# A change to a kernel

A Trainium2 kernel in raw Bass. Each change is traced through the code before it is run; then its result is given, and at the end why.

## The inputs

From the reference program:

~~~python
D_MODEL = 1024
BATCH = 1
SEQ = 2048
DEPTH = 1
F32 = jnp.float32
EPS = 1e-6
N_MEM = 256
D_MIX = D_MODEL
D_A = D_MIX // 4
D_B = D_MIX // 4
D_C = D_MIX // 4
D_D = D_MIX - D_A - D_B - D_C
HG_HEADS = 4
HG_DK = D_A // HG_HEADS
HG_DV = D_A // HG_HEADS
HG_CHUNK = 64
LRU_BLOCKS = 4
LRU_BW = D_B // LRU_BLOCKS
LRU_CONV = 4
LRU_C = 8.0
S5_GROUP = 16
S5_GROUPS = D_C // S5_GROUP
S5_STATE = 64
RW_HEADS = 4
RW_HD = D_D // RW_HEADS
RW_DECAY_LORA = 32
RW_A_LORA = 32
RW_G_LORA = 64
RW_LN_EPS = 64e-5
P_D = 3 * D_D + RW_DECAY_LORA + RW_A_LORA + RW_G_LORA
XA_HEADS = 4
XA_HD = D_MODEL // XA_HEADS
D_FF = 2816
FFN_CONV = 3
IN_SIZES = (D_A, D_A, D_A, D_A, D_B, D_B, D_C, P_D)
P_IN = sum(IN_SIZES)
IN_SPLITS = tuple(int(v) for v in np.cumsum(IN_SIZES)[:-1])
RW_SPLITS = tuple(int(v) for v in np.cumsum((D_D, D_D, D_D, RW_DECAY_LORA, RW_A_LORA, RW_G_LORA))[:-1])
kernel_name = 'hymba_style_hgrn2_rglru_s5_rwkv7_hybrid'
~~~

The reference program's inputs, by name, type and shape:

~~~text
x: float32 [1, 2048, 1024]
mem: float32 [1, 256, 1024]
lb_param: float32 [1, 256]
mix_norm: float32 [1, 1024]
w_in: float32 [1, 1024, 2688]
w_out: float32 [1, 1024, 1024]
hg_norm: float32 [1, 256]
lru_conv_w: float32 [1, 4, 256]
lru_conv_b: float32 [1, 256]
lru_wa: float32 [1, 4, 64, 64]
lru_ba: float32 [1, 4, 64]
lru_wx: float32 [1, 4, 64, 64]
lru_bx: float32 [1, 4, 64]
lru_lam: float32 [1, 4, 64]
lru_norm: float32 [1, 256]
s5_a_re: float32 [1, 16, 64]
s5_a_im: float32 [1, 16, 64]
s5_log_dt: float32 [1, 16]
s5_b_re: float32 [1, 16, 64, 16]
s5_b_im: float32 [1, 16, 64, 16]
s5_c_re: float32 [1, 16, 16, 64]
s5_c_im: float32 [1, 16, 16, 64]
s5_d: float32 [1, 256]
s5_w_glu: float32 [1, 256, 256]
s5_b_glu: float32 [1, 256]
s5_norm: float32 [1, 256]
rw_mu: float32 [1, 896]
rw_w0: float32 [1, 256]
rw_w_up: float32 [1, 32, 256]
rw_a0: float32 [1, 256]
rw_a_up: float32 [1, 32, 256]
rw_g_up: float32 [1, 64, 256]
rw_k_k: float32 [1, 256]
rw_k_a: float32 [1, 256]
rw_r_k: float32 [1, 4, 64]
rw_ln_g: float32 [1, 256]
rw_ln_b: float32 [1, 256]
xa_norm: float32 [1, 1024]
xa_mem_norm: float32 [1, 1024]
xa_wq: float32 [1, 1024, 1024]
xa_wkv: float32 [1, 1024, 2048]
xa_wo: float32 [1, 1024, 1024]
ffn_norm: float32 [1, 1024]
ffn_w_up: float32 [1, 1024, 5632]
ffn_conv_w: float32 [1, 3, 5632]
ffn_conv_b: float32 [1, 5632]
ffn_w_down: float32 [1, 2816, 1024]
final_norm: float32 [1024]
~~~

## The kernel

This version passes the check below. Parts that the changes do not touch are left out, as marked.

~~~python
from contextlib import ExitStack
import concourse.bass as bass
import numpy as np
from concourse import mybir
F32 = mybir.dt.float32
F32R = mybir.dt.float32r
I32 = mybir.dt.int32
ALU = mybir.AluOpType
ACT = mybir.ActivationFunctionType
AX_X = mybir.AxisListType.X
P = 128
SEQ, D_MODEL, N_MEM = 2048, 1024, 256
KT = D_MODEL // P
G2 = 2
TB = 512
NB = SEQ // TB
TC = 128
NCH = SEQ // TC
CB = TB // TC
EPS = 1e-6
RW_LN_EPS = 64e-5
LRU_C = 8.0
# ... lines 23 to 29 left out
FEATURES = (("lat", 20), ("k", 16), ("k", 17), ("r", 14), ("r", 15), ("v", 18), ("v", 19), ("bx", 10), ("bx", 11),
            ("by", 8), ("by", 9), ("f", 2), ("f", 3), ("q", 0), ("q", 1), ("g", 6), ("g", 7),
            ("a_v", 4), ("a_v", 5), ("c_u", 12), ("c_u", 13))
NF = len(FEATURES)
# ... lines 34 to 36 left out
class Signal:
    def __init__(self, sem, n=1, unit=1, seed=0):
        self.sem, self.n, self.unit, self.seed = sem, n, unit, seed
    def at(self, p, k=None, back=0):
        k = self.n if k is None else k + 1
        return self.sem, p * (self.n * self.unit) + ((self.seed - back) * self.n + k) * self.unit
    def seed_by(self, engine):
        engine.sem_inc(self.sem, self.seed * self.n * self.unit)
class Own:
    def __init__(self, engine, sem, p=0, n=0):
        self.engine, self.sem, self.p, self.n, self.k = engine, sem, p, n, 0
    def done(self, instruction, signal=None, k=0):
        if signal is None:
            instruction.then_inc(self.sem, 1)
            self.k += 1
            self.engine.wait_ge(self.sem, self.p * self.n + self.k)
        else:
            instruction.then_inc(signal.sem, 1)
            self.engine.wait_ge(*signal.at(self.p, k))
    def check(self):
        assert self.k == self.n, f"{self.k} instructions of its own in a pass, {self.n} were said"
def load_constants(nc, ctx, mixers, D):
    def sb(name, shape, dt=F32):
        return ctx.enter_context(nc.sbuf_tensor(name, shape, dt))
    def sem(name):
        return ctx.enter_context(nc.semaphore(name))
    n_prm = D["prm"].shape[1]
    prm = sb("prm_sb", [P, n_prm])
    cst = sb("cst", [P, 3 * P + TB])
    derived = sb("derived", [P, 8 * G2])
    masks = mixers.enter_context(nc.sbuf_tensor("masks_sb", [P, 2 * P + len(LEVELS) * HD], F32))
    lora = mixers.enter_context(nc.sbuf_tensor("lora_sb", [P, 6, P], F32))
    lru_w = mixers.enter_context(nc.sbuf_tensor("lru_w_sb", [P, 4, P], F32))
# ... lines 70 to 76 stand in the diff
        return prm[:, where[name] + t:where[name] + t + 1]
    def cols(name, n):
        return prm[:, where[name]:where[name] + n]
    def col_at(name, t):
        return prm[:, bass.ds(where[name] + t, 1)]
    C["col"], C["cols"], C["col_at"] = col, cols, col_at
# ... lines 83 to 116 stand in the diff
        def sb(name, shape, dt=F32):
            return mem.enter_context(nc.sbuf_tensor(name, shape, dt))
        def bank(name, shape):
            return mem.enter_context(nc.psum_tensor(name, shape, F32))
        def sig(name, n=1, unit=1, seed=0):
            return Signal(nc.alloc_semaphore(name), n, unit, seed)
# ... lines 123 to 129 stand in the diff
        z = sb("z", [P, Z_TILES, 1 + TB])
        z_last = sb("z_last", [P, 1])
        bx = sb("bx", [P, G2, LRU_TAPS - 1 + TB])
        T = {n: sb("t_" + n, [P, G2, TB]) for n in (
# ... lines 134 to 145 stand in the diff
        col, ident, headones, ones = C["col"], C["ident"], C["headones"], C["ones"]
# ... lines 147 to 157 stand in the diff
        z_mixed, lat_act, k_sq, ss_root, rk_ready = (sig("z_mixed", Z_TILES), sig("lat_act"), sig("k_sq", G2),
# ... lines 159 to 165 left out
        r_stored = sig("r_stored", G2, 16, 1)
# ... lines 167 to 188 stand in the diff
                    for a, name in enumerate(names):
                        for t in range(G2 if name != "r" else 0):
                            src = T["h" if name == "yb" else name][:, t]
# ... lines 192 to 194 left out
            def store(results):
                for out, src in results:
                    sp.dma_start(out, src).then_inc(stored.sem, 16)
            def store_last(p):
                at = bass.ds(p * CB, CB)
                def features(part, name, src):
                    for t in range(G2):
                        sp.dma_start(D[part][at, :, (SCAN if part == "scan" else LATE).index(name), t].rearrange("c p n -> p c n"),
                                     src[:, t].rearrange("p (c n) -> p c n", c=CB)).then_inc(stored.sem, 16)
                def tokens(name, src):
                    sp.dma_start(D[name][at].rearrange("c p n -> p c n"), src).then_inc(stored.sem, 16)
# ... lines 206 to 212 left out
                sp.wait_ge(*vaux_out.at(p, 3))
# ... lines 214 to 220 left out
                sp.wait_ge(*vaux_out.at(p, 5))
# ... lines 222 to 227 left out
                tokens("cu", tok[:, :, G2 * P:])
# ... lines 229 to 245 stand in the diff
                        sp.wait_ge(*z_mixed.at(p, 4))
                        sp.sem_inc(s1_hold, 1)
                        for t in range(G2):
                            out = D["scan"][bass.ds(p * CB, CB), :, SCAN.index("r"), t].rearrange("c p n -> p c n")
# ... lines 250 to 259 stand in the diff
        def late_tile(m):
            return T["a" if m < G2 else "f"][:, m % G2]
        @block.gpsimd
        def _(pool):
            def run(p, has_next):
# ... lines 265 to 284 stand in the diff
                    pe.matmul(aux_a[:, m % 2], lhs, rhs, start=True, stop=True).then_inc(aux_done.sem, 1)
                def dve_bank_free(m):
# ... lines 287 to 292 stand in the diff
                    if n in (9, 10):
# ... lines 294 to 306 left out
                    if n in (16, 17):
                        t = n - 16
                        dve_bank_free(4 + t)
# ... lines 310 to 322 stand in the diff
                        mm = pe.transpose(aux_a[:, m % 2, j * P:(j + 1) * P], late_tile(m)[:, j * P:(j + 1) * P], ident)
                    mm.then_inc(aux_done.sem, 1)
                for n in range(NF):
                    pe.wait_ge(*(proj_out.at(p, n - 3) if n >= 3 else proj_out.at(p, NF - 3 + n, back=1)))
                    pe.wait_ge(*w_split.at(p, n))
                    for k in range(KT):
                        if n == 0:
                            pe.wait_ge(*hn_ready.at(p, k))
                        at = slice(k * P, (k + 1) * P)
# ... lines 332 to 361 stand in the diff
            def norm_root(p):
                act.wait_ge(*ms_ready.at(p))
                act.activation(rstd[:], mean_sq[:], ACT.Sqrt).then_inc(root.sem, 1)
            ACT_OWN = 6
            def run(p, has_next):
                own = Own(act, act_own, p, ACT_OWN)
                act.wait_ge(*dve_end.at(p, back=1))
                act.wait_ge(*vaux_done.at(p, back=1))
# ... lines 370 to 375 stand in the diff
                    act.wait_ge(*aux_done.at(p, m))
                    own.done(act.activation(dst, aux_a[:, m % 2], func, bias=bias), aux_out, m)
                def root_b():
                    act.wait_ge(*vaux_out.at(p, 6))
# ... lines 380 to 397 left out
                for t in range(G2):
# ... lines 399 to 416 stand in the diff
                for t in range(G2):
                    act.activation(T["k"][:, t], T["k"][:, t], ACT.Copy, scale=C["one_minus_lb"][:, t:t + 1])
# ... lines 419 to 421 left out
                own.done(act.activation(T["ag"][:], T["ag"][:], ACT.Exp, scale=-1.0))
                for t in range(G2):
# ... lines 424 to 435 stand in the diff
                for t in range(G2):
# ... lines 437 to 439 left out
                for m in range(2 * G2):
                    if m + 1 < 2 * G2:
                        take(TOK + m + 1, late_tile(m + 1))
                    if m == (2 if has_next else 0):
                        act.wait_ge(*out_b.at(p))
# ... lines 445 to 453 stand in the diff
                        root_b()
# ... lines 455 to 470 stand in the diff
            start.done(dve.memset(h_last[:], 0.0))
# ... lines 472 to 491 stand in the diff
# ... lines 492 to 499 left out
                for t in range(G2):
                    dve.wait_ge(*proj_out.at(p, 7 + t))
                    xc = T["xc"][:, t]
                    last = LRU_TAPS - 1
# ... lines 504 to 510 left out
                for t in range(G2):
# ... lines 512 to 519 stand in the diff
                for t in range(G2):
# ... lines 521 to 526 left out
                    own.done(dve.tensor_scalar(T["a"][:, t], T["a"][:, t], col("rw_k_a", t), C["one_minus_ka"][:, t:t + 1],
                                               ALU.mult, ALU.add))
# ... lines 529 to 536 stand in the diff
# ... lines 537 to 541 left out
                for t in range(G2):
                    own.done(dve.scalar_tensor_tensor(T["e"][:, t], T["f"][:, t], 0.0, T["e"][:, t], ALU.min, ALU.subtract))
                dve.wait_ge(*lb_log.at(p))
# ... lines 545 to 550 stand in the diff
                    dve.wait_ge(*th_ready.at(p, t))
                    own.done(dve.tensor_tensor(T["inv"][:, t], T["decay"][:, t], T["decay"][:, t], ALU.mult))
                    own.done(dve.scalar_tensor_tensor(T["gr"][:, t], T["inv"][:, t], 1.0, T["gr"][:, t], ALU.add, ALU.mult),
                             om_ready, t)
                    own.done(dve.tensor_tensor(T["xc"][:, t], T["xc"][:, t], T["gi"][:, t], ALU.mult))
                for t in range(G2):
# ... lines 557 to 562 stand in the diff
                    own.done(dve.tensor_tensor_scan(T["h"][:, t], T["decay"][:, t], T["xc"][:, t], h_last[:, t:t + 1],
# ... lines 564 to 567 left out
                for t in range(G2):
                    dve.wait_ge(*proj_out.at(p, 15 + t))
# ... lines 570 to 576 stand in the diff
                own.done(dve.reciprocal(T["inv"][:, 0], T["inv"][:, 0]))
                for t in range(G2):
# ... lines 579 to 588 stand in the diff
    def sb(name, shape):
        return ctx.enter_context(nc.sbuf_tensor(name, shape, F32))
# ... lines 591 to 606 left out
def s5_first_powers(dve, me, S5, loaded, dt_done, decay_arg, angle, sines):
    v, raw, re, im, L = S5["v"], S5["raw"], S5["re"], S5["im"], S5_BLOCK
    ts, stt, tt = dve.tensor_scalar, dve.scalar_tensor_tensor, dve.tensor_tensor
    for x in (S5["b_pad"][:], S5["c_pad"][:, :, 0:L - 1], re[:, 0], im[:, 0]):
        last = dve.memset(x, 0.0)
    me.done(last)
    me.done(dve.memset(re[:, 0], 1.0))
    dve.wait_ge(*loaded.at(0, 1))
# ... lines 615 to 669 left out
def scan_chunks(nc, ctx, D, C, S5):
    with ExitStack() as mem:
        def sb(name, shape, dt=F32):
            return mem.enter_context(nc.sbuf_tensor(name, shape, dt))
        def bank(name, shape):
            return mem.enter_context(nc.psum_tensor(name, shape, F32))
        def sig(name, n=1, unit=1, seed=0):
            return Signal(nc.alloc_semaphore(name), n, unit, seed)
# ... lines 678 to 718 left out
        ident, level_mask, pair_mask = C["ident"], C["level_mask"], C["pair_mask"]
# ... lines 720 to 722 left out
        loaded = [sig(f"loaded{u}", 2, 16) for u in range(2)]
# ... lines 724 to 741 left out
        own = {n: sig("s2_own_" + n).sem for n in ("dve_a", "dve_b", "start", "s5", "s5_act")}
        s5_loaded, s5_tables, u_in = sig("s5_loaded", 2, 16), sig("s5_tables", 3, 16), sig("u_in", 1, 16)
        decay_arg, dt_done, angle, sines = sig("decay_arg"), sig("dt_done"), sig("angle"), sig("sines")
        block = mem.enter_context(nc.Block())
# ... lines 746 to 759 left out
        def _(sp):
            for s in stored:
                s.seed_by(sp)
            def load(p, u):
                at = bass.ds(p, 1)
                for dst, src in ((feats[u][:], D["scan"][at, :, 0:len(SCAN) - 1]), (cs[u][:, :, 1:], D["scan"][at, :, len(SCAN) - 1])):
                    names = " ".join("bcd"[:len(src.shape) - 2])
                    sp.dma_start(dst, src.rearrange(f"a p {names} -> (a p) {names}")).then_inc(loaded[u].sem, 16)
            def load_v(p, u):
                at = bass.ds(p, 1)
                for dst, src in ((va[u][:], D["va"][at]), (vd[u][:], D["vd"][at])):
                    sp.dma_start(dst, src.rearrange("a p b -> (a p) b")).then_inc(v_loaded[u].sem, 16)
            def run(i, k, u, steps, has_b):
                if steps > 0:
                    sp.wait_ge(*out_done.at(i + 1, back=2))
                    load_v(i + 1, 1 - u)
                if steps > 2:
                    sp.wait_ge(*raw_used.at(i + 1))
                    load(i + 3, 1 - u)
                if has_b:
                    sp.wait_ge(*oy_out.at(i))
                    sp.dma_start(D["oy"][bass.ds(i, 1)].rearrange("a p k t n -> (a p) k t n"), oy[u][:]).then_inc(stored[u].sem, 16)
# ... lines 782 to 787 left out
            src = D["cu"].rearrange("c n x -> (c n x)").rearrange("(h s m) -> s h m", h=2, s=P)
# ... lines 789 to 793 left out
        def _(pool):
# ... lines 795 to 798 left out
            def prepare(p, k, u):
                pool.wait_ge(*loaded[u].at(k))
                q, kk, cum = feats[u][:, Q], feats[u][:, K], feats[u][:, CUM]
                for part in PARTS:
                    for m in part:
# ... lines 804 to 807 left out
                        last = pool.tensor_tensor(x1, c1, middle, ALU.subtract)
# ... lines 809 to 817 left out
            def run(i, k, u, steps, has_b):
                if steps > 0:
                    n = i + 1
                    pool.wait_ge(*low_out.at(n))
                    pool.wait_ge(*inv_out.at(n - 1)) if has_b else None
                    for m in range(NI):
                        pool.tensor_tensor(off[:, m], low[:], heads(level_mask[:, m + 1:m + 2], HD), ALU.mult).then_inc(off_ready.sem, 1)
                if steps > 1:
                    if has_b:
                        pool.wait_ge(*scored_a.at(i, 1))
                    prepare(i + 2, k + 1, u)
# ... lines 829 to 1072 left out
            def blocks():
                return ((j, rows(j)) for j in range(2))
# ... lines 1075 to 1259 left out
        def sb(name, shape, dt=F32):
            return mem.enter_context(nc.sbuf_tensor(name, shape, dt))
        def sig(name, n=1, unit=1, seed=0):
            return Signal(nc.alloc_semaphore(name), n, unit, seed)
# ... lines 1264 to 1285 left out
        ident, ones, col = C["ident"], C["ones"], C["col"]
        loaded = sig("s5_late_loaded", 2, 16)
# ... lines 1288 to 1298 left out
        own_v = sig("s5_dve_own").sem
        block = mem.enter_context(nc.Block())
        @block.sync
        def _(sp):
            for dst, src in ((corner, "s5_corner"), (w_glu, "s5_glu")):
                sp.dma_start(dst[:], D[src]).then_inc(loaded.sem, 16)
            for b in range(NB):
                sp.wait_ge(*yc_ready.at(0, b))
                for t in range(G2):
                    sp.dma_start(D["late"][b * CB:(b + 1) * CB, :, len(LATE) - 1, t].rearrange("c p n -> p c n"),
                                 yt[:, t, b * TB:(b + 1) * TB].rearrange("p (c n) -> p c n", c=CB)).then_inc(stored.sem, 16)
            sp.wait_ge(*stored.at(0))
# ... lines 1311 to 1472 left out
        def sb(name, shape, dt=F32):
            return mem.enter_context(nc.sbuf_tensor(name, shape, dt))
        def sig(name, n=1, unit=1, seed=0):
            return Signal(nc.alloc_semaphore(name), n, unit, seed)
# ... lines 1477 to 1480 left out
        w = [sb(f"w_out_{n}", [P, KT, D_MODEL], F32R) for n in ("high", "low")]
        x_t = [sb(f"m_x{u}", [P, D_MODEL]) for u in range(2)]
# ... lines 1483 to 1485 left out
        mix = [[sb(f"mix_{n}{u}", [P, KT, TC], F32R) for n in ("high", "low")] for u in range(2)]
# ... lines 1487 to 1490 left out
        headones, col = C["headones"], C["col"]
        w_in = [sig(f"w_out_in{j}", 1, 16) for j in range(PIECES)]
        w_high, w_split = sig("w_out_high", PIECES), sig("w_out_split", PIECES)
        loaded = [sig(f"m_loaded{u}", 3, 16) for u in range(2)]
# ... lines 1495 to 1500 left out
        block = mem.enter_context(nc.Block())
# ... lines 1502 to 1519 left out
            def load_x(p, u):
                sp.dma_start(x_t[u][:], D["x"][bass.ds(p * TC, TC)]).then_inc(x_loaded[u].sem, 16)
# ... lines 1522 to 1579 left out
        def _(pool):
            def finish(p, u):
                pool.wait_ge(*S["rstd"].at(p))
                o = whole[u][:, 0:G2]
                Own(pool, own_pool, p, 1).done(pool.tensor_tensor(o, oy[u][:, 0], head_var[:, 0], ALU.mult))
                pool.tensor_tensor(o, o, late[u][:, AG], ALU.mult).then_inc(S["o_mixed"].sem, 1)
            def parts(p, i, u, has_before, has_next, has_after):
                if has_next:
                    finish(p + 1, 1 - u)
            tiles(nc.gpsimd.Fori, parts, lambda: finish(0, 0))
# ... lines 1590 to 1600 left out
            def high(p, u):
                act.wait_ge(*S["y_mixed"].at(p))
                act.wait_ge(*S["o_mixed"].at(p))
                act.wait_ge(*S["w_done"].at(p, back=2))
                act.activation(mix[u][0][:], whole[u][:], ACT.Copy).then_inc(S["mix_high"].sem, 1)
# ... lines 1606 to 1679 left out
        def sb(name, shape, dt=F32):
            return mem.enter_context(nc.sbuf_tensor(name, shape, dt))
        def sig(name, n=1, unit=1, seed=0):
            return Signal(nc.alloc_semaphore(name), n, unit, seed)
# ... lines 1684 to 1687 left out
        key_w = [sb(f"key_w_{n}", [P, KT, XA_HEADS * N_MEM], F32R) for n in ("high", "low")]
        val_w = [sb(f"val_w_{n}", [P, XA_HEADS * MT, D_MODEL], F32R) for n in ("high", "low")]
        ident, col, cols = C["ident"], C["col"], C["cols"]
# ... lines 1691 to 1718 left out
                def _(sp):
                    sp.dma_start(m_t[:], D["mem"].rearrange("(j p) n -> p j n", p=P)).then_inc(m_in.sem, 16)
                    for n in range(NT):
                        if n >= NW:
                            sp.wait_ge(*multiplied(n - NW))
                        if n < KVT:
                            src = D["wkv"][n]
                        elif n < KVT + KT:
                            src = D["wq_t"][n - KVT]
                        else:
                            src = D["wo"][n - KVT - KT]
                        sp.dma_start(ring[:, n % NW], src).then_inc(w_in[n % NW].sem, 16)
# ... lines 1731 to 1818 left out
        x_t = [sb(f"s3_x{u}", [P, D_MODEL]) for u in range(NX)]
# ... lines 1820 to 1822 left out
        hn_t = [sb(f"hn_t_{n}", [P, KT, TC], F32R) for n in ("high", "low")]
# ... lines 1824 to 1827 left out
        prob_t = [sb(f"prob_t_{n}", [P, XA_HEADS * MT, TC], F32R) for n in ("high", "low")]
# ... lines 1829 to 1840 left out
        own = {n: sig("s3_own_" + n).sem for n in ("dve_soft", "dve_n1", "dve_n2", "dve_hn", "sp_hold")}
        block = mem.enter_context(nc.Block())
# ... lines 1843 to 1855 left out
            def load_x(i, c):
                sp.dma_start(buffer(c)[:], D["h1"][bass.ds((NX * i + c) * TC, TC)]).then_inc(x_loaded[c % NX].sem, 16)
# ... lines 1858 to 1932 left out
            def squares(c, ms, ss):
                act.activation(s3_junk[:], buffer(c)[:], ACT.Square, accum_out=ms[:]).then_inc(S[ss].sem, 1)
# ... lines 1935 to 2039 left out
def gated_mlp(nc, ctx, D, C):
    with ExitStack() as mem:
        def sb(name, shape, dt=F32):
            return mem.enter_context(nc.sbuf_tensor(name, shape, dt))
        def sem(name):
            return nc.alloc_semaphore(name)
# ... lines 2046 to 2065 left out
        sumsq, rms = sb("ffn_sumsq", [P, CB]), sb("ffn_rms", [P, CB])
# ... lines 2067 to 2079 left out
        def bank(name, s):
            return ps[:, (len(PRODUCTS) * s + PRODUCTS.index(name)) % NPS]
# ... lines 2082 to 2092 left out
        loaded = [sem(f"ffn_loaded{u}") for u in range(RING)]
        beside = sems("ffn_beside", ("b21", "b22"))
        down_high, down_split, down_used = sem("down_high"), sem("down_split"), sem("down_used")
        summed, added, squared, ms_ready, root_ready, inv_ready, scaled = (sem("ffn_" + n) for n in (
            "summed", "added", "squared", "ms_ready", "root_ready", "inv_ready", "scaled"))
# ... lines 2098 to 2138 left out
        gain, junk = region("p1")[:, 0:D_MODEL], region("p1")[:, D_MODEL:2 * D_MODEL]
        block = mem.enter_context(nc.Block())
        @block.sync
        def _(sp):
            def load_w(s):
                u = load_at["w", s][0]
                sp.dma_start(ring[:, u, 0:2 * D_MODEL].rearrange("p (g n) -> p g n", g=2), D["w_up"][s % FF_T])\
                  .then_inc(loaded[u], 16)
# ... lines 2147 to 2401 left out
        def _(dve):
# ... lines 2403 to 2496 left out
                dve.scalar_tensor_tensor(gate[:, s % 2], rows(s % 2, 0)[:, 1:1 + GT], C["col"]("ffn_conv_w1", s % FF_T),
                                         gate[:, s % 2], ALU.mult, ALU.add).then_inc(gate_one, 1)
            def gate_tap_two(s):
                dve.wait_ge(gate_one, s + 1)
                dve.scalar_tensor_tensor(gate[:, s % 2], rows(s % 2, 0)[:, 0:GT], C["col"]("ffn_conv_w0", s % FF_T),
                                         gate[:, s % 2], ALU.mult, ALU.add).then_inc(gate_two, 1)
# ... lines 2503 to 2505 left out
                dve.scalar_tensor_tensor(value(n), at[:, VAL + 1:SLOT - 1], C["col"]("ffn_conv_w1", f), value(n),
                                         ALU.mult, ALU.add).then_inc(value_one, 1)
                dve.wait_ge(value_one, n + 1)
                dve.scalar_tensor_tensor(value(n), at[:, VAL:SLOT - 2], C["col"]("ffn_conv_w0", f), value(n),
                                         ALU.mult, ALU.add).then_inc(value_two, 1)
# ... lines 2511 to 2536 left out
            for s in range(SETS):
                g, j = divmod(s, FF_T)
                more, turn = s + 1 < SETS, g + 1 < GROUPS and j == FF_T - 1
# ... lines 2540 to 2600 left out
            def mean(b, t, n):
                dve.wait_ge(squared, b * CB + t + n)
                dve.tensor_scalar(rms[:, t:t + n], sumsq[:, t:t + n], 1.0 / D_MODEL, EPS, ALU.mult, ALU.add).then_inc(ms_ready, n)
# ... lines 2604 to 2606 left out
            def scale(b, t):
# ... lines 2608 to 2628 left out
            dve.wait_ge(h2_in[(NB - 1) % 2], 16 * ((NB - 1) // 2 + 1))
# ... lines 2630 to 2657 left out
    at, n = {}, 0
    for name, a in parts.items():
        at[name] = n
        n += a.shape[1]
    return np.ascontiguousarray(np.concatenate(list(parts.values()), 1)), at
def constants():
# ... lines 2664 to 2666 left out
    cst = np.concatenate([np.eye(P), heads, np.ones((P, P)), reset], 1).astype(np.float32)
# ... lines 2668 to 2672 left out
def lay_out(i):
# ... lines 2674 to 2679 stand in the diff
    lora = np.zeros((P, 6, P), np.float32)
# ... lines 2681 to 2683 left out
    lru_w = np.zeros((P, 4, P), np.float32)
# ... lines 2685 to 2714 left out
def build(nc, D):
    with ExitStack() as ctx:
        with ExitStack() as mixers:
            C = load_constants(nc, ctx, mixers, D)
# ... lines 2719 to 2733 left out
    D = {n: nc.dram_tensor("in_" + n, a.shape, F32, kind="ExternalInput").ap() for n, a in arrays.items()}
    D["prm_at"] = prm_at
    for n, shape in SCRATCH.items():
        D[n] = nc.dram_tensor("scratch_" + n, shape, F32, kind="Internal").ap()
# ... lines 2738 to 2741 left out
~~~

## The check

Each version is built for the chip and then run in the instruction-level simulator with its race detector on. The run must end, and the outputs must be finite and agree with the reference within bounds. A version can fail by a data race, a semaphore race, a deadlock, NaN or inf, wrong values, a read of memory that it has not written, or a refusal by the build. The simulator fills memory that was never written with NaN and refuses most reads of bytes that still belong to an earlier tile. The race detector takes semaphore waits and drains, with what follows from them, as order. Queue order serves between TensorE's matmuls and transposes, except in the row-tile case below; on another engine it does not order a compute instruction's write after an earlier compute instruction's read, whatever the distance. It also counts as data races, when nothing orders them, two engines on one PSUM bank and 32-partition quadrant, reads included; two matmuls from different row tiles of one tiling mode into one bank and quadrant; and two Pool instructions in which different Q7 cores both read or both write the same 16 partitions, the cores being counted from each operand's start partition. A wait on an engine's compute instruction covers its earlier compute instructions. Most reads of SBUF or PSUM bytes last written under another tensor's name are refused, padding included.

## Change 1, to the kernel above

~~~diff
--- before.py
+++ after.py
@@ -70,7 +70,8 @@
     C = {"prm": prm, "ident": cst[:, 0:P], "headones": cst[:, P:2 * P], "ones": cst[:, 2 * P:3 * P], "reset": cst[:, 3 * P:],
          "pair_mask": masks[:, 0:2 * P].rearrange("p (m n) -> p m n", m=2),
          "level_mask": masks[:, 2 * P:].rearrange("p (m n) -> p m n", n=HD),
-         "lora": lora, "lru_w": lru_w, "loaded": sem("constants_loaded"), "loaded_n": 5 * 16,
+         "lora": lora, "lru_w": lru_w, "loaded": sem("constants_loaded"), "loaded_n": 3 * 16,
+         "first_loaded": sem("constants_first"), "first_loaded_n": 2 * 16,
          "prepared": sem("constants_prepared")}
     where = D["prm_at"]
     def col(name, t=0):
@@ -83,34 +84,33 @@
     d = [derived[:, G2 * i:G2 * (i + 1)] for i in range(8)]
     C["log_a"], C["neg_log_a"], C["one_minus_lb"], C["lb"], C["one_minus_ka"], C["zero"] = d[0], d[1], d[2], d[3], d[4], d[7]
     own_a, own_v = sem("prep_act_own"), sem("prep_dve_own")
-    with nc.Block() as block:
-        @block.sync
-        def _(sp):
-            for dst, src in ((prm[:], D["prm"]), (cst[:], D["cst"]), (masks[:], D["masks"]), (lora[:], D["lora"]),
-                             (lru_w[:], D["lru_w"])):
-                sp.dma_start(dst, src).then_inc(C["loaded"], 16)
-        @block.scalar
-        def _(act):
-            own = Own(act, own_a)
-            act.wait_ge(C["loaded"], C["loaded_n"])
-            own.done(act.activation(d[5], cols("lru_lam", G2), ACT.Abs))
-            own.done(act.activation(d[5], d[5], ACT.Exp, scale=-1.0))
-            own.done(act.activation(d[5], d[5], ACT.Ln, bias=1.0))
-        @block.vector
-        def _(dve):
-            own = Own(dve, own_v)
-            dve.wait_ge(C["loaded"], C["loaded_n"])
-            own.done(dve.memset(d[7], 0.0))
-            own.done(dve.tensor_scalar(d[6], cols("lru_lam", G2), -1.0, 0.0, ALU.mult, ALU.max))
-            dve.wait_ge(own_a, 3)
-            own.done(dve.tensor_tensor(d[6], d[6], d[5], ALU.add))
-            own.done(dve.tensor_scalar(d[0], d[6], -LRU_C, None, ALU.mult))
-            own.done(dve.tensor_scalar(d[1], d[6], LRU_C, None, ALU.mult))
-            own.done(dve.tensor_tensor(d[3], cols("lb_param", G2), cols("lb_param", G2), ALU.subtract))
-            own.done(dve.tensor_scalar(d[3], d[3], 0.0, None, ALU.max))
-            own.done(dve.tensor_scalar(d[2], d[3], -1.0, 1.0, ALU.mult, ALU.add))
-            own.done(dve.tensor_scalar(d[4], cols("rw_k_a", G2), -1.0, 1.0, ALU.mult, ALU.add))
-            dve.memset(d[7], 0.0).then_inc(C["prepared"], 1)
+    def load_first(sp):
+        for dst, src in ((cst[:], D["cst"]), (prm[:], D["prm"])):
+            sp.dma_start(dst, src).then_inc(C["first_loaded"], 16)
+    def load_rest(sp):
+        for dst, src in ((lora[:], D["lora"]), (lru_w[:], D["lru_w"]), (masks[:], D["masks"])):
+            sp.dma_start(dst, src).then_inc(C["loaded"], 16)
+    def prepare_on_act(act):
+        own = Own(act, own_a)
+        act.wait_ge(C["first_loaded"], C["first_loaded_n"])
+        own.done(act.activation(d[5], cols("lru_lam", G2), ACT.Abs))
+        own.done(act.activation(d[5], d[5], ACT.Exp, scale=-1.0))
+        own.done(act.activation(d[5], d[5], ACT.Ln, bias=1.0))
+    def prepare_on_dve(dve):
+        own = Own(dve, own_v)
+        dve.wait_ge(C["first_loaded"], C["first_loaded_n"])
+        own.done(dve.memset(d[7], 0.0))
+        own.done(dve.tensor_scalar(d[6], cols("lru_lam", G2), -1.0, 0.0, ALU.mult, ALU.max))
+        own.done(dve.tensor_tensor(d[3], cols("lb_param", G2), cols("lb_param", G2), ALU.subtract))
+        own.done(dve.tensor_scalar(d[3], d[3], 0.0, None, ALU.max))
+        own.done(dve.tensor_scalar(d[2], d[3], -1.0, 1.0, ALU.mult, ALU.add))
+        own.done(dve.tensor_scalar(d[4], cols("rw_k_a", G2), -1.0, 1.0, ALU.mult, ALU.add))
+        dve.wait_ge(own_a, 3)
+        own.done(dve.tensor_tensor(d[6], d[6], d[5], ALU.add))
+        own.done(dve.tensor_scalar(d[0], d[6], -LRU_C, None, ALU.mult))
+        own.done(dve.tensor_scalar(d[1], d[6], LRU_C, None, ALU.mult))
+        dve.memset(d[7], 0.0).then_inc(C["prepared"], 1)
+    C["load_first"], C["load_rest"], C["prepare_on_act"], C["prepare_on_dve"] = load_first, load_rest, prepare_on_act, prepare_on_dve
     return C
 def project_and_prepare(nc, ctx, D, C):
     with ExitStack() as mem:
@@ -123,7 +123,9 @@
         WR = 3
         w_ring = sb("w_ring", [P, WR, D_MODEL])
         w_high, w_low = (sb("w_" + n, [P, WR, D_MODEL], F32R) for n in ("high", "low"))
-        x_t = sb("x_t", [P, CB, D_MODEL])
+        x_tok = sb("x_tok", [P, D_MODEL])
+        x_turned = sb("x_turned", [P, KT, TB])
+        diag = sb("rstd_diag", [P, 2, P])
         hn = [sb(f"hn_{n}", [P, KT, TB], F32R) for n in ("high", "low")]
         mean_sq = sb("mean_sq", [P, CB])
         rstd = sb("rstd", [P, CB])
@@ -134,12 +136,12 @@
             "by", "f", "q", "ag", "e", "k", "csig", "a", "kk", "b", "kp", "dg", "bonus", "sq", "inv",
             "xc", "gr", "gi", "decay")}
         T["cum"], T["h"] = T["e"], T["gi"]
-        junk = T["f"][:].rearrange("p t n -> p (t n)")
+        first_tok = [T[n][:].rearrange("p t n -> p (t n)") for n in ("xc", "gr", "gi", "decay")]
         dz = T["inv"][:, 0]
         tok = sb("tok", [P, CB, 2 * G2 * P])
         v_tok = sb("v_tok", [P, CB, G2 * P])
         h_last = sb("h_last", [P, G2])
-        turn = bank("turn", [P, 2, TB])
+        rstd_wide = bank("rstd_wide", [P, TB])
         proj = bank("proj", [P, 3, TB])
         aux_a = bank("aux_a", [P, 2, TB])
         aux_v = bank("aux_v", [P, TB])
@@ -147,11 +149,13 @@
         chunk_start = C["reset"]
         TOK = NF - 2 * G2
         NA = 10 + 2 * G2
-        x_in = sig("x_in", 1, 16)
+        x_in, first_x_in = sig("x_in", CB, 16), [sig(f"first_x_in{j}", 1, 16) for j in range(CB)]
+        xt_in = [sig(f"xt_in{k}", 1, 16) for k in range(KT)]
         w_high_ready, w_split = sig("w_high_ready", NF), sig("w_split", NF)
         w_in = [sig(f"w_in{s}", len(range(s, NF, WR)), 16) for s in range(WR)]
-        sumsq, ms_ready, root, xn_ready = sig("sumsq"), sig("ms_ready"), sig("root"), sig("xn_ready")
-        turned, hn_ready = sig("turned", KT), sig("hn_ready", KT)
+        sumsq, ms_ready, root = sig("sumsq", CB), sig("ms_ready"), sig("root")
+        diag_ready, wide_ready, x_normed = sig("diag_ready", CB), sig("wide_ready", CB), sig("x_normed", KT)
+        hn_free, hn_high, hn_ready = sig("hn_free", KT), sig("hn_high", KT), sig("hn_ready", KT)
         proj_done, proj_out = sig("proj_done", NF, 1, 1), sig("proj_out", NF, 1, 1)
         aux_done, aux_out = sig("aux_done", NA), sig("aux_out", NA, 1, 1)
         vaux_done, vaux_out = sig("vaux_done", 7, 1, 1), sig("vaux_out", 7, 1, 1)
@@ -167,22 +171,32 @@
         dve_end = sig("dve_end", 1, 1, 1)
         stored = sig("stored", (len(SCAN) + 3) * G2 + 3, 16, 1)
         dve_own, act_own = sig("s1_dve_own").sem, sig("s1_act_own").sem
-        norm_dve, norm_act, gain_dve = (sig(n).sem for n in ("norm_dve_own", "norm_act_own", "gain_dve_own"))
+        norm_dve = sig("norm_dve_own").sem
         s1_hold = sig("s1_hold").sem
         block = mem.enter_context(nc.Block())
-        def blocks(fori, run):
-            with fori(0, NB - 1) as p:
-                run(p, True)
-            run(NB - 1, False)
+        def blocks(run):
+            for p in range(NB):
+                run(p, p < NB - 1)
+        def x_tile(p, j):
+            return x_tok[:] if p else first_tok[j]
         @block.sync
         def _(sp):
-            def load_x(p):
-                sp.dma_start(x_t[:], D["x"][bass.ds(p * TB, TB)].rearrange("(j p) n -> p j n", p=P)).then_inc(x_in.sem, 16)
+            def load_x(p, j):
+                done = x_in if p else first_x_in[j]
+                sp.dma_start(x_tile(p, j), D["x"][p * TB + j * P:p * TB + (j + 1) * P]).then_inc(done.sem, 16)
+            def load_x_turned(p):
+                for k in range(KT):
+                    sp.dma_start(x_turned[:, k], D["x_t"][k, :, p * TB:(p + 1) * TB]).then_inc(xt_in[k].sem, 16)
             def load_w(n):
                 sp.dma_start(w_ring[:, n % WR], D["w_feat"][n].rearrange("p k n -> p (k n)")).then_inc(w_in[n % WR].sem, 16)
-            load_x(0)
-            for n in range(WR):
-                load_w(n)
+            for j in range(CB):
+                load_x(0, j)
+            C["load_first"](sp)
+            load_w(0)
+            load_x_turned(0)
+            load_w(1)
+            C["load_rest"](sp)
+            load_w(2)
             def results(p):
                 at = bass.ds(p * CB, CB)
                 for part, names in (("scan", SCAN), ("late", LATE[:4])):
@@ -229,17 +243,20 @@
                 sp.wait_ge(*dve_end.at(p))
                 features("late", "yb", T["h"])
             def run(p, has_next, has_before=True):
+                if has_next:
+                    load_x(p + 1, 0)
+                    sp.wait_ge(*hn_ready.at(p))
+                    load_x_turned(p + 1)
                 if has_before:
                     sp.wait_ge(*dve_end.at(p - 1))
-                    sp.sem_inc(s1_hold, 1)
                     left = list(results(p - 1))
-                if has_next:
-                    sp.wait_ge(*turned.at(p))
-                    sp.sem_inc(s1_hold, 1)
-                    load_x(p + 1)
                 for n in range(WR, NF + (WR if has_next else 0)):
                     sp.wait_ge(*proj_done.at(p, n - WR))
                     load_w(n % NF)
+                    if has_next and n in (12, 15, 17):
+                        j = (12, 15, 17).index(n)
+                        sp.wait_ge(*sumsq.at(p + 1, j))
+                        load_x(p + 1, j + 1)
                     if has_before and n < WR + 5:
                         store(left[(n - WR) * 5:(n - WR + 1) * 5])
                     if n == 9:
@@ -250,10 +267,8 @@
                             sp.dma_start(out, z[:, 3 + t, 1:].rearrange("p (c n) -> p c n", c=CB)).then_inc(r_stored.sem, 16)
             r_stored.seed_by(sp)
             stored.seed_by(sp)
-            run(0, True, False)
-            with nc.sync.Fori(1, NB - 1) as p:
-                run(p, True)
-            run(NB - 1, False)
+            for p in range(NB):
+                run(p, p < NB - 1, p > 0)
             store_last(NB - 1)
             sp.wait_ge(*stored.at(NB - 1))
             sp.wait_ge(*r_stored.at(NB - 1))
@@ -265,20 +280,19 @@
                 for n in range(NF):
                     pool.wait_ge(*w_high_ready.at(p, n))
                     pool.tensor_tensor(w_low[:, n % WR], w_ring[:, n % WR], w_high[:, n % WR], ALU.subtract).then_inc(w_split.sem, 1)
-            blocks(nc.gpsimd.Fori, run)
+            blocks(run)
         @block.tensor
         def _(pe):
             for s in (proj_done, vaux_done):
                 s.seed_by(pe)
-            pe.wait_ge(C["loaded"], C["loaded_n"])
-            def turn_block(p):
-                pe.wait_ge(*xn_ready.at(p))
-                for k in range(KT):
-                    if k >= 2:
-                        pe.wait_ge(*hn_ready.at(p, k - 2))
-                    for j in range(CB):
-                        mm = pe.transpose(turn[:, k % 2, j * P:(j + 1) * P], x_t[:, j, k * P:(k + 1) * P], ident)
-                    mm.then_inc(turned.sem, 1)
+            pe.wait_ge(C["first_loaded"], C["first_loaded_n"])
+            def spread_rstd(p):
+                if p:
+                    pe.wait_ge(*x_normed.at(p - 1))
+                for j in range(CB):
+                    pe.wait_ge(*diag_ready.at(p, j))
+                    pe.matmul(rstd_wide[:, j * P:(j + 1) * P], ones, diag[:, j % 2], start=True, stop=True)\
+                      .then_inc(wide_ready.sem, 1)
             def run(p, has_next):
                 def for_act(m, lhs, rhs):
                     pe.wait_ge(*(aux_out.at(p, m - 2) if m >= 2 else aux_out.at(p, m + NA - 2, back=1)))
@@ -287,6 +301,7 @@
                     pe.wait_ge(*(vaux_out.at(p, m - 1) if m else vaux_out.at(p, back=1)))
                 def small_products(n):
                     if n == 6:
+                        pe.wait_ge(C["loaded"], C["loaded_n"])
                         pe.wait_ge(*lat_act.at(p))
                         for m in range(6):
                             for_act(m, C["lora"][:, m], z[:, 0, 1:])
@@ -310,13 +325,13 @@
                         for j in range(CB):
                             mm = pe.transpose(aux_v[:, j * P:(j + 1) * P], z[:, 5 + t, 1 + j * P:1 + (j + 1) * P], ident)
                         mm.then_inc(vaux_done.sem, 1)
-                def sum_of_squares_b():
+                def sum_of_squares_b(p):
                     pe.wait_ge(*out_b_sq.at(p))
-                    dve_bank_free(6)
+                    pe.wait_ge(*vaux_out.at(p, 5))
                     for t in range(G2):
                         mm = pe.matmul(aux_v[:], ones, T["sq"][:, t], start=t == 0, stop=t == G2 - 1)
                     mm.then_inc(vaux_done.sem, 1)
-                def with_tokens_across(m):
+                def with_tokens_across(m, p):
                     pe.wait_ge(*proj_out.at(p, TOK + m))
                     pe.wait_ge(*aux_out.at(p, 10 + m - 2))
                     for j in range(CB):
@@ -332,30 +347,40 @@
                         for i, (lhs, rhs) in enumerate(((w_high[:, n % WR, at], hn[0]), (w_high[:, n % WR, at], hn[1]),
                                                         (w_low[:, n % WR, at], hn[0]))):
                             mm = pe.matmul(proj[:, n % 3], lhs, rhs[:, k], start=k == i == 0, stop=k == KT - 1 and i == 2)
+                        if n == NF - 1 and has_next and k < KT - 1:
+                            mm.then_inc(hn_free.sem, 1)
                     mm.then_inc(proj_done.sem, 1)
                     small_products(n)
+                    if n == 17 and has_next:
+                        spread_rstd(p + 1)
+                    if n == 0 and p:
+                        with_tokens_across(2 * G2 - 1, p - 1)
+                        sum_of_squares_b(p - 1)
                     if n == NF - 2 and not has_next:
-                        sum_of_squares_b()
+                        sum_of_squares_b(p)
                     if n > TOK:
-                        with_tokens_across(n - 1 - TOK)
-                with_tokens_across(2 * G2 - 1)
-                if has_next:
-                    turn_block(p + 1)
-                    sum_of_squares_b()
-            turn_block(0)
-            blocks(nc.tensor.Fori, run)
+                        with_tokens_across(n - 1 - TOK, p)
+                if not has_next:
+                    with_tokens_across(2 * G2 - 1, p)
+            spread_rstd(0)
+            blocks(run)
         @block.scalar
         def _(act):
             for s in (proj_out, aux_out):
                 s.seed_by(act)
-            act.wait_ge(C["prepared"], 1)
-            def squares(p):
-                own = Own(act, norm_act, p, CB - 1)
-                act.wait_ge(*x_in.at(p))
-                for j in range(CB):
-                    own.done(act.activation(junk, x_t[:, j], ACT.Square, accum_out=mean_sq[:, j:j + 1]),
-                             *((sumsq,) if j == CB - 1 else ()))
-                own.check()
+            def squares(p, j):
+                act.wait_ge(*(x_in.at(p - 1, j) if p else first_x_in[j].at(0)))
+                act.activation(x_tile(p, j), x_tile(p, j), ACT.Square, accum_out=mean_sq[:, j:j + 1]).then_inc(sumsq.sem, 1)
+            def high_tokens(p):
+                for k in range(KT):
+                    act.wait_ge(*x_normed.at(p, k))
+                    if p:
+                        act.wait_ge(*free_at(p, k))
+                    act.activation(hn[0][:, k], x_turned[:, k], ACT.Copy).then_inc(hn_high.sem, 1)
+            def free_at(p, k):
+                if k == KT - 1:
+                    return proj_done.at(p - 1, NF - 1)
+                return hn_free.sem, (p - 1) * (KT - 1) + k + 1
             def high(p, n):
                 act.wait_ge(*w_in[n % WR].at(p, n // WR))
                 act.activation(w_high[:, n % WR], w_ring[:, n % WR], ACT.Copy).then_inc(w_high_ready.sem, 1)
@@ -370,6 +395,10 @@
                 def take(n, dst, func=ACT.Copy):
                     if n + 2 < NF:
                         high(p, n + 2)
+                    elif has_next:
+                        high(p + 1, n + 2 - NF)
+                    if n == NF - 1 and has_next:
+                        high_tokens(p + 1)
                     act.wait_ge(*proj_done.at(p, n))
                     own.done(act.activation(dst, proj[:, n % 3], func), proj_out, n)
                 def take_small(m, dst, func, bias=0.0):
@@ -399,18 +428,20 @@
                     act.wait_ge(*z_mixed.at(p, 1 + t))
                     own.done(act.activation(T["sq"][:, t], z[:, 1 + t, 1:], ACT.Square, scale=col("rw_k_k", t)), k_sq, t)
                 if has_next:
-                    squares(p + 1)
+                    squares(p + 1, 0)
                 for t in range(G2):
                     take(9 + t, T["by"][:, t], ACT.Gelu_apprx_tanh)
                 act.wait_ge(*vaux_out.at(p, 1))
                 own.done(act.activation(T["inv"][:], T["inv"][:], ACT.Sqrt), ss_root)
-                if has_next:
-                    norm_root(p + 1)
                 for m in range(2 * G2):
                     take_small(6 + m, T["gr" if m < G2 else "gi"][:, m % G2], ACT.Sigmoid,
                                col("lru_ba" if m < G2 else "lru_bx", m % G2))
+                if has_next:
+                    squares(p + 1, 1)
                 for t in range(G2):
                     take(11 + t, T["f"][:, t])
+                if has_next:
+                    squares(p + 1, 2)
                 for t in range(G2):
                     take(13 + t, T["q"][:, t], ACT.Silu)
                 own.done(act.activation(T["k"][:], T["f"][:], ACT.Sigmoid, scale=-1.0))
@@ -424,12 +455,16 @@
                     act.wait_ge(*csig_done.at(p, t))
                     act.activation(T["decay"][:, t], T["gr"][:, t], ACT.Exp, scale=C["log_a"][:, t:t + 1]).then_inc(a_ready.sem, 1)
                 own.done(act.activation(T["e"][:], T["e"][:], ACT.Ln, bias=1.0), f_log)
+                if has_next:
+                    squares(p + 1, 3)
                 for t in range(G2):
                     last = act.activation(T["ag"][:, t], T["ag"][:, t], ACT.Ln, bias=1.0, scale=C["lb"][:, t:t + 1])
                 own.done(last, lb_log)
                 for t in range(G2):
                     own.done(act.activation(T["gr"][:, t], T["gr"][:, t], ACT.Tanh, scale=C["neg_log_a"][:, t:t + 1]),
                              th_ready, t)
+                if has_next:
+                    norm_root(p + 1)
                 act.wait_ge(*lf_done.at(p))
                 for t in range(G2):
                     take(15 + t, T["ag"][:, t], ACT.Silu)
@@ -445,9 +480,6 @@
                         for t in range(G2):
                             own.done(act.activation(T["sq"][:, t], T["h"][:, t], ACT.Square), *((out_b_sq,) if t else ()))
                     act.wait_ge(*aux_done.at(p, 10 + m))
-                    if m == 2 * G2 - 1 and has_next:
-                        for n in range(2):
-                            high(p + 1, n)
                     own.done(act.activation(tok[:, :, m * P:(m + 1) * P], aux_a[:, m % 2].rearrange("p (j n) -> p j n", j=CB),
                                             ACT.Copy), aux_out, 10 + m)
                     if m == 2 * G2 - 2 and not has_next:
@@ -455,16 +487,19 @@
                 if has_next:
                     root_b()
                 own.check()
-            squares(0)
+            for j in range(CB):
+                squares(0, j)
             norm_root(0)
-            for n in range(2):
-                high(0, n)
-            blocks(nc.scalar.Fori, run)
+            high(0, 0)
+            high_tokens(0)
+            high(0, 1)
+            C["prepare_on_act"](act)
+            act.wait_ge(C["prepared"], 1)
+            blocks(run)
         @block.vector
         def _(dve):
             for s in (vaux_out, conv_done, dve_end):
                 s.seed_by(dve)
-            dve.wait_ge(C["prepared"], 1)
             start = Own(dve, sig("s1_dve_start").sem)
             start.done(dve.memset(z[:, :, 0:1], 0.0))
             start.done(dve.memset(bx[:, :, 0:LRU_TAPS - 1], 0.0))
@@ -472,20 +507,24 @@
             def mean_square(p):
                 dve.wait_ge(*sumsq.at(p))
                 dve.tensor_scalar(mean_sq[:], mean_sq[:], 1.0 / D_MODEL, EPS, ALU.mult, ALU.add).then_inc(ms_ready.sem, 1)
-            def scale_block(p):
+            def diagonals(p):
                 own = Own(dve, norm_dve, p, 1)
                 dve.wait_ge(*root.at(p))
                 own.done(dve.reciprocal(rstd[:], rstd[:]))
                 for j in range(CB):
-                    last = dve.tensor_scalar(x_t[:, j], x_t[:, j], rstd[:, j:j + 1], None, ALU.mult)
-                last.then_inc(xn_ready.sem, 1)
-            def gained(p):
-                own = Own(dve, gain_dve, p, KT)
+                    if j >= 2:
+                        dve.wait_ge(*wide_ready.at(p, j - 2))
+                    dve.tensor_scalar(diag[:, j % 2], ident, rstd[:, j:j + 1], None, ALU.mult).then_inc(diag_ready.sem, 1)
+            def normed(p):
+                dve.wait_ge(*wide_ready.at(p))
                 for k in range(KT):
-                    dve.wait_ge(*turned.at(p, k))
-                    own.done(dve.tensor_scalar(hn[0][:, k], turn[:, k % 2], col("mix_norm", k), None, ALU.mult))
-                    dve.scalar_tensor_tensor(hn[1][:, k], turn[:, k % 2], col("mix_norm", k), hn[0][:, k], ALU.mult,
-                                             ALU.subtract).then_inc(hn_ready.sem, 1)
+                    dve.wait_ge(*xt_in[k].at(p))
+                    dve.scalar_tensor_tensor(x_turned[:, k], x_turned[:, k], col("mix_norm", k), rstd_wide[:], ALU.mult, ALU.mult)\
+                       .then_inc(x_normed.sem, 1)
+            def low_tokens(p):
+                for k in range(KT):
+                    dve.wait_ge(*hn_high.at(p, k))
+                    dve.tensor_tensor(hn[1][:, k], x_turned[:, k], hn[0][:, k], ALU.subtract).then_inc(hn_ready.sem, 1)
             def run(p, has_next):
                 own = Own(dve, dve_own, p, 59)
                 for n in range(Z_TILES):
@@ -512,8 +551,6 @@
                     dve.wait_ge(*aux_out.at(p, t))
                     own.done(dve.tensor_tensor_scan(T["csig"][:, t], chunk_start, T["decay"][:, t], 0.0, ALU.mult, ALU.add),
                              csig_done, t)
-                if has_next:
-                    mean_square(p + 1)
                 for t in range(G2):
                     dve.wait_ge(*vaux_done.at(p, t))
                     own.done(dve.tensor_scalar(T["inv"][:, t], aux_v[:], 1e-24, None, ALU.max), vaux_out, t)
@@ -529,8 +566,6 @@
                     own.done(dve.tensor_tensor(T["kp"][:, t], k, T["a"][:, t], ALU.mult))
                     own.done(dve.scalar_tensor_tensor(T["sq"][:, t], z[:, 3 + t, 1:], col("rw_r_k", t), T["kp"][:, t],
                                                       ALU.mult, ALU.mult), rk_ready, t)
-                if has_next:
-                    scale_block(p + 1)
                 for t in range(G2):
                     dve.wait_ge(*proj_out.at(p, 11 + t))
                     own.done(dve.tensor_scalar(T["ag"][:, t], T["f"][:, t], -40.0, None, ALU.max),
@@ -545,6 +580,9 @@
                 for t in range(G2):
                     own.done(dve.tensor_tensor(T["e"][:, t], T["e"][:, t], T["ag"][:, t], ALU.add),
                              *((lf_done,) if t else ()))
+                if has_next:
+                    mean_square(p + 1)
+                    diagonals(p + 1)
                 for t in range(G2):
                     own.done(dve.tensor_tensor_scan(T["cum"][:, t], chunk_start, T["e"][:, t], 0.0, ALU.mult, ALU.add))
                 for t in range(G2):
@@ -557,6 +595,8 @@
                     dve.wait_ge(*vaux_done.at(p, 4 + t))
                     own.done(dve.tensor_copy(v_tok[:, :, t * P:(t + 1) * P], aux_v[:].rearrange("p (j n) -> p j n", j=CB)),
                              vaux_out, 4 + t)
+                if has_next:
+                    normed(p + 1)
                 for t in range(G2):
                     dve.wait_ge(*om_root.at(p, t))
                     own.done(dve.tensor_tensor(T["xc"][:, t], T["xc"][:, t], T["gr"][:, t], ALU.mult))
@@ -570,7 +610,7 @@
                     own.done(dve.tensor_scalar(T["ag"][:, t], T["ag"][:, t], col("hg_norm", t), None, ALU.mult),
                              *((ag_ready,) if t else ()))
                 if has_next:
-                    gained(p + 1)
+                    low_tokens(p + 1)
                 dve.wait_ge(*vaux_done.at(p, 6))
                 own.done(dve.tensor_scalar(T["inv"][:, 0], aux_v[:], 1.0 / (G2 * P), EPS, ALU.mult, ALU.add), vaux_out, 6)
                 dve.wait_ge(*b_root.at(p))
@@ -579,10 +619,13 @@
                     own.done(dve.scalar_tensor_tensor(T["h"][:, t], T["h"][:, t], col("lru_norm", t), T["inv"][:, 0],
                                                       ALU.mult, ALU.mult), *((dve_end,) if t else ()))
                 own.check()
+            dve.wait_ge(C["first_loaded"], C["first_loaded_n"])
             mean_square(0)
-            scale_block(0)
-            gained(0)
-            blocks(nc.vector.Fori, run)
+            diagonals(0)
+            normed(0)
+            low_tokens(0)
+            C["prepare_on_dve"](dve)
+            blocks(run)
 S5_GROUPS, S5_STATE, S5_WIDTH = 16, 64, 16
 S5_BLOCK = P // S5_WIDTH
 def s5_buffers(nc, ctx):
@@ -2674,6 +2717,7 @@
     a, k = {}, lambda w: w.reshape(KT, P, -1).transpose(1, 0, 2)
     w_in = i["w_in"][0]
     a["x"] = i["x"][0]
+    a["x_t"] = i["x"][0].T.reshape(KT, P, SEQ)
     a["w_feat"] = np.stack([k(w_in[:, c * P:(c + 1) * P]) for _, c in FEATURES])
     a["prm"], at = parameter_columns(i)
     a["cst"], a["masks"] = constants()
~~~

### Trace

**Step 1. The diff, hunk by hunk.**
- `load_constants`: five loads split into `first_loaded` (cst, prm; 32) and `loaded` (lora, lru_w, masks; 48). The block becomes four functions, and the DVE wait for `own_a` 3 moves later.
- Buffers: `x_t` [P,4,1024] goes. `x_tok` [P,1024], `x_turned` [P,8,512] and `diag` [P,2,128] come. `turn` (2 banks) becomes `rstd_wide` (1 bank).
- Signals: `x_in` (4×16), `first_x_in`, `xt_in`, `sumsq` (4), `diag_ready`, `wide_ready`, `x_normed`, `hn_free`, `hn_high`.
- `Fori` loops become Python loops.
- SP: x tiles are loaded at pass start and at n = 12, 15, 17; `load_x_turned` follows `hn_ready`.
- PE: `turn_block` becomes `spread_rstd`, called at n == 17. The last token transpose and `sum_of_squares_b` move to n == 0 of the next pass.
- ACT: per-tile squares, `high_tokens`, and `high(p + 1, ...)` inside `take`; `norm_root` moves later.
- DVE: `diagonals`, `normed` and `low_tokens` replace `scale_block` and `gained`; `mean_square` moves to after `lf_done`.
- Host: array `x_t` [8,128,2048].

**Step 2. Constants.** Does anything read cst, prm, lora or lru_w too early? PE and DVE wait `first_loaded` 32; ACT reads prm in `prepare_on_act` after the same wait. The LoRA products wait `loaded` 48 at n == 6, and the LRU products come later on PE. d[6] is written before `own_a` 3 and added to after it. The derived columns are covered for ACT by `prepared`. These reads are ordered.

**Step 3. x tiles.** `load_x(2, 0)` overwrites `x_tok` after `squares(1, 3)`. SP in pass 0 ended by waiting `proj_done.at(0, 20)`; PE at n = 20 had waited `proj_out.at(0, 17)`, and ACT's take 17 comes after `squares(1, 3)`. A wait on an engine's compute instruction covers its earlier compute instructions, so the overwrite is ordered. Within a pass, tile j+1 waits `sumsq.at(p + 1, j)`. SP at n = 12 loads weight 12 before waiting sumsq 0, and ACT needs only weights up to 10 before `squares(1, 0)`; n = 15 and 17 are similar. No cycle there.

**Step 4. hn reuse.** `hn_free` rises 7 times per pass, at k = 0..6 of n = 20. `free_at(1, 0)` is 1, `free_at(1, 6)` is 7, and k = 7 uses `proj_done.at(0, 20)`. `low_tokens` inherits that through `hn_high`. The Trainium skill's tensor page has matmuls start and complete in program order, so the last matmul for each k frees both halves.

**Step 5. Space.** PSUM drops from 8 banks to 7 (1+3+2+1). SBUF grows by 4096+16384+1024−16384 = 5120 bytes. Adding the printed tiles with Z_TILES = 7 and LRU_TAPS = 4:
- rings 36864, x_tok 4096, x_turned 16384, diag 1024, hn 32768;
- z 14364, bx 4120, nineteen T tiles 77824, tok 8192, v_tok 4096, small ones about 100;
- cst 3584, derived 64, lora 3072, lru_w 2048.

That is about 208600 bytes, before 1024 plus 256 per level for the masks, and prm. The skill's SBUF page leaves about 208 KiB, or 212992. LEVELS, the prm width and possible other `ctx` tiles are left out, so the total cannot be formed; it is close, and nothing printed shows an overrun.

**Step 6. The reciprocal-root spread, first pass.** `diagonals(0)` writes diag slots 0 and 1, then waits `wide_ready.at(0, 0)` = 1 before j = 2. PE runs `spread_rstd(0)` at once: it waits `diag_ready` 1 and issues the matmul, raising `wide_ready` to 1, and so on up to 4. `normed(0)` waits 4. The prologue finishes.

**Step 7. The same handshake inside run(0).** `diagonals(1)` is called after the `lf_done` additions. Its j = 2 line is `dve.wait_ge(*wide_ready.at(p, j - 2))`, which with p = 1 asks for 1·4+1 = 5. The count stands at 4. Only `spread_rstd(1)` raises it, and PE calls that after `small_products(n)` at `if n == 17 and has_next`.

What must PE pass first? `small_products(17)` runs `dve_bank_free(4 + t)` with t = 1, so `vaux_out.at(0, 4)`: with n = 7 and seed 1 the value is 7+5 = 12. DVE's seed gives 7, and vaux_out 0..3 give 11. The twelfth increment is `own.done(dve.tensor_copy(v_tok[:, :, t * P:(t + 1) * P], ...), vaux_out, 4 + t)` with t = 0.

Where does that copy stand on DVE? In `run` the order is the `e` additions with `lf_done`, then `mean_square(p + 1)`, `diagonals(p + 1)`, the `cum` scans, the `th_ready` group, the `h` scan, and only then the `v_tok` loop. The copy is behind `diagonals(1)`.

**Step 8. Can the cycle be broken?** Could PE reach `spread_rstd(1)` another way? The other call is `spread_rstd(0)`, before `blocks`. Could `vaux_out` reach 12 from another increment? Its printed positions are 0/1 (`inv`), 4/5 (`v_tok`) and 6, each in its own slot; 6 comes later on DVE, and a signal of 7 per pass leaves two for 2/3. Could DVE skip the wait? A queue waits in program order, and `diag` has two slots, so j = 2 waits unconditionally. Thus DVE waits for `wide_ready` 5 and PE for `vaux_out` 12, each held by the other. This needs no timing luck.

**Step 9. Do the engines get that far?** `mean_square(1)` needs all four `sumsq`; `squares(1, 3)` precedes `lb_log` on ACT, and its tile is loaded after `proj_done` 14 and `sumsq` 2, both reachable. `norm_root(1)` needs only `ms_ready`. So DVE reaches j = 2, after writing diag slots 0 and 1. PE reaches n = 17 with `proj_out` 14 and the weight split, and stops. ACT later stops in `high_tokens(1)` for `x_normed`.

**Step 10. Remaining places.** `rstd_wide` is rewritten only after `x_normed.at(p - 1)`, and `normed` has one PSUM tensor input, so it is legal. `sum_of_squares_b(p - 1)` waits `vaux_out` 5 of its own pass. Neither changes the finding.

**Step 11. Weighing.** The cycle between `diagonals(1)` on DVE and `small_products(17)` on PE occurs in the first pass on every schedule. An SBUF refusal would come earlier but is not shown by the printed lines. The forecast is that the run stops in pass 0 with DVE and PE waiting on each other.

Verdict before the run: it deadlocks (chance of passing: 3 in 100).

### Result

The version deadlocked.

~~~text
DeadlockException: Deadlock detected!
simulate(): machine quiescent with 30 timeline(s) still parked — deadlock:
  core 0 I-1117: parked on SemWait { wait: SyncWait { sync_type: semaphore, id: 137, ant_name: Some("vaux_out"), wait_mode: sem_ge_imm, wait_value: Some(12), wait_reg: None }, receive_overhead_ns: 29 }
  core 0 I-131: parked on SemWait { wait: SyncWait { sync_type: semaphore, id: 132, ant_name: Some("proj_done"), wait_mode: sem_ge_imm, wait_value: Some(40), wait_reg: None }, receive_overhead_ns: 0 }
  core 0 I-3346: parked on SemWait { wait: SyncWait { sync_type: semaphore, id: 146, ant_name: Some("om_ready"), wait_mode: sem_ge_imm, wait_value: Some(1), wait_reg: None }, receive_overhead_ns: 8 }
  core 0 I-4323: parked on SemWait { wait: SyncWait { sync_type: semaphore, id: 127, ant_name: Some("wide_ready"), wait_mode: sem_ge_imm, wait_value: Some(5), wait_reg: None }, receive_overhead_ns: 7 }
[cut]
~~~

## Trying a fix

Step 7 found it: `vaux_out` 12 is PE's wait in `small_products(17)`, `wide_ready` 5 is DVE's in `diagonals(1)`. With PE's order and both waits kept, the first `v_tok` copy must run before DVE's wait. Calling `diagonals` just before `normed` supplies this, while `mean_square` stays where `norm_root` needs it.

~~~diff
--- before.py
+++ after.py
@@ -583,5 +583,4 @@
                 if has_next:
                     mean_square(p + 1)
-                    diagonals(p + 1)
                 for t in range(G2):
                     own.done(dve.tensor_tensor_scan(T["cum"][:, t], chunk_start, T["e"][:, t], 0.0, ALU.mult, ALU.add))
@@ -597,4 +596,5 @@
                              vaux_out, 4 + t)
                 if has_next:
+                    diagonals(p + 1)
                     normed(p + 1)
                 for t in range(G2):
~~~

Both `v_tok` copies need only transposes that PE issues before `spread_rstd(1)`, so PE passes `vaux_out` 12 and then answers each diagonal. `norm_root` has what it needs from the unmoved `mean_square`, and no count or buffer changes. The remaining risk is a fault hidden so far: the `hn_free` handshake, the token transposes carried into the next pass, and reuse of `x_tok` have not yet run beyond pass 0. Chance of passing: 80 in 100.

The patched version passed the check.

The run confirms that pass 0 and the later passes complete with correct outputs; the patched version was not run on a chip. The patch cures the fault. It gives up the early place of the diagonals. They share DVE's queue with the `cum` scans and the `v_tok` copies, and PE could not start `spread_rstd(p + 1)` before the first `v_tok` copy in any case. The two-slot `diag` handshake remains inside the pass, and no printed line needs the same mending.

## Why change 1 failed

What decides is the order in the code: each engine meets its waits in program order, so a signal that one engine awaits must not depend on work behind that wait on its own queue.

The `vaux_out` wait also stood in the kernel before the change. There `scale_block(p + 1)` waited only for `root` from ACT, and `turn_block(p + 1)` ran after the pass's products.

A chip would hang too (not run): the Trainium skill's page on debugging hangs names an unsatisfiable set of semaphore waits as a cause.

The trace in hindsight. The forecast of a deadlock was right, and Step 7 decided it.

Step 7 is false where it puts the `h` scan before the `v_tok` loop: the printed lines have the `v_tok` copies first, then the wait for `om_root` and the scan. The copies still stand behind `diagonals(p + 1)`, so the verdict holds.

Step 9 is false in "ACT later stops in `high_tokens(1)`". That call is inside `take(20)`, after `take(18)`, which needs `proj_done` 21 + 19 = 40. PE is held in `small_products(17)` with `proj_done` at 21 + 18 = 39, so ACT cannot reach that call. The messages also report a wait for `om_ready` 1, which DVE raises only behind `diagonals(1)`; the line that waits for it is left out.

Step 5 left the SBUF total open because `LEVELS` and the `prm` width are left out; the simulation ran, so space did not refuse the build. Step 8's account of `vaux_out` positions 2/3 rested partly on left-out lines, and the parked wait bears it out. The pass of the patched version shows that the check finds no second fault in the later passes.

To carry over. When a change adds or moves a wait from one engine to another, list what the producer must itself pass before it can signal, through other engines as well, and check that none of it depends on work that stands later on the waiting engine's own queue.
